# A change to a kernel

A Trainium2 kernel in Tile. Each change is traced through the code before it is run; then its result is given, and at the end why.

## The inputs

From the reference program:

~~~python
D_MODEL = 1024
BATCH = 1
SEQ = 512
DEPTH = 1
D_RNN = 1280
RNN_BLOCKS = 10
RNN_BW = D_RNN // RNN_BLOCKS
CONV_W = 4
LRU_C = 8.0
N_HEADS = 8
HEAD_DIM = 128
D_ATT = N_HEADS * HEAD_DIM
KV_RANK = 256
IDX_HEADS = 8
IDX_DIM = 64
TOPK_MAX = 256
Q_BLOCK = 128
IDX_SCALE = IDX_DIM ** -0.5 * IDX_HEADS ** -0.5
ATT_SCALE = HEAD_DIM ** -0.5
N_GROUPS = 4
EXP_PER_GROUP = 8
N_EXPERTS = N_GROUPS * EXP_PER_GROUP
TOP_K_INNER = 2
D_EXPERT = 512
MOE_BLOCK = 128
N_BRANCH = 2
EPS = 1e-6
SPLITS = (D_RNN, D_RNN, D_ATT, KV_RANK, IDX_HEADS * IDX_DIM, IDX_DIM, IDX_HEADS, N_BRANCH * D_MODEL)
D_IN = sum(SPLITS)
DEPTH_2 = 2
GRID_W = 64
NA_HEADS = 8
NA_HEAD_DIM = 64
NA_WIDTH = NA_HEADS * NA_HEAD_DIM
NA_WIN_ROWS = 8
NA_WIN_COLS = 16
NA_COL_BLOCK = NA_WIN_COLS
NA_KEY_COL_BLOCK = 2 * NA_WIN_COLS
DIFF_HEADS = 4
DIFF_HEAD_DIM = 64
DIFF_QK_WIDTH = DIFF_HEADS * 2 * DIFF_HEAD_DIM
DIFF_V_WIDTH = DIFF_HEADS * 2 * DIFF_HEAD_DIM
MLA_HEADS = 8
MLA_NOPE_DIM = 64
MLA_V_DIM = 64
def setup_inputs(seed=0):
    out = dict(first_inputs(seed))
    for name, value in second_inputs(seed + 1).items():
        if name != "x":
            out[name + "_2"] = value
    return out
def setup_inputs(seed=0):
    import zlib
    import numpy as np
    out = dict(_drawn_inputs(seed))
    spreads = {}
    factors = {'b_mod': 3.206,
     'norm1_g': 5.235,
     'conv_b': 6.79,
     'b_rg_a': 8.0,
     'b_rg_x': 8.0,
     'kv_norm_g': 8.0,
     'norm2_g': 7.306,
     'b_group': 7.373,
     'b_expert': 8.0,
     'final_g': 5.48,
     'b_gate_2': 8.0,
     'na_rpb_2': 8.0,
     'diff_lambda_2': 6.224,
     'diff_subln_g_2': 8.0,
     'mla_q_norm_g_2': 8.0,
     'mla_kv_norm_g_2': 8.0,
     'w_mla_qb_2': 5.013,
     'w_mla_kvb_2': 2.988}
    for name, (base, spread) in spreads.items():
        noise = np.random.default_rng([zlib.crc32(name.encode()), seed]).standard_normal(out[name].shape)
        drawn = base * np.exp(spread * noise) if base else spread * noise
        out[name] = __import__('jax').numpy.asarray(drawn.astype(out[name].dtype))
    for name, factor in factors.items():
        out[name] = (out[name] * factor).astype(out[name].dtype)
    return out
~~~

## The kernel

This version passes the check below. Parts that the changes do not touch are left out, as marked.

~~~python
import math
from contextlib import ExitStack
import numpy as np
import concourse.bass as bass
import concourse.tile as tile
from concourse import mybir
from concourse.bass import ds
F32 = mybir.dt.float32
F32R = mybir.dt.float32r
BF16 = mybir.dt.bfloat16
I32 = mybir.dt.int32
AF = mybir.ActivationFunctionType
OP = mybir.AluOpType
AX = mybir.AxisListType.X
PSUM = bass.MemoryType.PSUM
DRAM = bass.MemoryType.DRAM
# ... lines 17 to 22 left out
def constants():
# ... lines 24 to 37 left out
    for name, rot in (("rope8", 16), ("rope16", 32)):
# ... lines 39 to 41 left out
        cs = np.stack([np.cos(ang), np.sin(ang)], 0).astype(np.float32)
        c[name] = np.ascontiguousarray(cs.transpose(2, 0, 1, 3))
    m = np.zeros((128, 4, 32), np.float32)
    for n in range(4):
        ks = min(max(16 * n - 8, 0), 32)
        for q in range(128):
            qc = 16 * n + q // 8
            ws = min(max(qc - 8, 0), 48)
# ... lines 50 to 53 left out
def build(ctx, tc, I, out, dbg=None):
    nc = tc.nc
    V, S, G, PE = nc.vector, nc.scalar, nc.gpsimd, nc.tensor
    cp = ctx.enter_context(tc.tile_pool(name="cp", bufs=1))
    sb = ctx.enter_context(tc.tile_pool(name="sb", bufs=1))
    pp = ctx.enter_context(tc.tile_pool(name="pp", bufs=1, space=PSUM))
    dr = ctx.enter_context(tc.tile_pool(name="dr", bufs=1, space=DRAM))
    load = nc.sync.dma_start
    NB = dict(PG=24, PT=6, SG=5, SA=7, LO=4, RAW=3, WH=3, WL=3, SM=24)
    uid = [0]
    def t_(shape, dt, tag, name):
        uid[0] += 1
        return sb.tile(shape, dt, tag=tag, bufs=NB[tag], name=f"{name}_{uid[0]}")
    def pg(name, dt=F32R, shape=(128, 2, 512)):
        return t_(list(shape), dt, "PG", name)
    def pt_(name, dt=F32R, shape=(128, 2, 512)):
        return t_(list(shape), dt, "PT", name)
    def weave(*streams):
        live = [[g, n, 0] for g, n in streams]
# ... lines 73 to 96 left out
    def sa(name, w=512, dt=F32):
        return t_([128, w], dt, "SA", name)
    def sm(name, w, dt=F32):
        return t_([128, w], dt, "SM", name)
# ... lines 101 to 103 left out
    def trp(name):
        return mmp(name, "tr")
    def const(name, shape, dt=F32):
        return cp.tile(list(shape), dt, name=name)
    def f(ap):
        return ap.bitcast(F32)
    def split(hi, lo, src, eng=None):
        S.copy(hi, src)
        (eng or V).tensor_tensor(lo, src, f(hi), OP.subtract)
# ... lines 113 to 130 left out
    def columns(specs, tag):
        rows = t_([128, 128], F32, "SG", f"rows{tag}")
# ... lines 133 to 138 left out
        ps = trp(f"rowst{tag}")
# ... lines 140 to 254 left out
    class FM:
        def __init__(self, W, xs, base, end, eng=None):
# ... lines 257 to 285 left out
        def tile(self, c0, w=128, name="fm"):
            o = self.fetch(c0)
            ps = mmp(name)
            kt = len(self.xs)
            for (k0, g), raw in zip(self.kgs, self.raws):
                hi = t_([128, g, w], F32R, "WH", "wh")
                lo = t_([128, g, w], F32R, "WL", "wl")
                split(hi, lo, raw[:, :, o:o + w], self.eng)
                xs = self.xs[k0:k0 + g]
                mmk(ps[0:w, :], [((hi[:, k], lo[:, k]), (x[:, 0], x[:, 1])) for k, x in enumerate(xs)],
                    k0 == 0, k0 + g == kt)
            return ps
    class TM:
        def __init__(self, kt, W, c0, n, name="tm", lead=0, tail=0):
# ... lines 300 to 314 left out
        def piece(self, p, page=None):
            k0, k1, g1 = p
            raw = self.fetch(k0)
# ... lines 318 to 324 left out
        def prepare(self):
            if self.first is None:
                self.first = [self.piece(p) for p in self.pieces[:self.lead]]
            return self
        def run(self, xs, evac, nxt=None):
            n, kt = self.n, self.kt
            pss = [None] * 4
            def products(i, k, g, hi, lo):
                if pss[i] is None:
                    pss[i] = mmp(f"{self.name}{i}")
                tk = slice(i * 128, (i + 1) * 128)
# ... lines 336 to 357 left out
    def dense_tm_g(xs, W, c0, n, evac, name="tm", **k):
        yield from TM(len(xs), W, c0, n, name, **k).run(xs, evac)
    def lagging(gen, later, lag=1):
        for _ in gen:
# ... lines 362 to 366 left out
        for _ in dense_tm_g(*a, **k):
# ... lines 368 to 380 left out
    for i in range(4):
        sq = t_([128, 1024], F32, "WH", "sq")
        ms = sm("ms", 1)
        S.activation(sq, xt[i], AF.Square, accum_out=ms)
        V.tensor_scalar(ms, ms, 1.0 / 1024, 1e-6, OP.mult, OP.add)
        S.activation(xt[i], xt[i], AF.Copy, scale=rsqrt(ms, 1))
# ... lines 387 to 392 left out
    def mod_weights(j):
        raws = []
        k0 = 0
        while k0 < 8:
            big = PLAN[j][k0 // 2]
            g = 4 if big else 2
            raw = t_([128, g, 2, 256], F32, "RAW" if big else "PT", "raw")
# ... lines 400 to 405 left out
    def index_weights(j):
        raw = pg("qiw", F32)
# ... lines 408 to 420 left out
        ps = trp("modc")
# ... lines 422 to 437 left out
    def index_queries(j, raw):
# ... lines 439 to 441 left out
        for m in range(4):
            cs = slice(m * 128, m * 128 + 128)
# ... lines 444 to 464 left out
        S.activation(c, ps, AF.Copy, scale=r)
# ... lines 466 to 469 left out
    ps = fm.tile(4352, 72)
# ... lines 471 to 476 left out
    ps = trp("wit")
# ... lines 478 to 555 left out
        ps = fmx.tile(128 * b)
        y = sa("xc")
        S.activation(y, ps, AF.Identity, bias=col["conv_b"][:, b:b + 1], scale=col["conv_w"][:, 30 + b:31 + b])
# ... lines 559 to 572 left out
        S.activation(t, pr, AF.Sigmoid, bias=col["b_rg_a"][:, b:b + 1])
        S.activation(gx, pi, AF.Sigmoid, bias=col["b_rg_x"][:, b:b + 1])
        G.tensor_tensor(gx, gx, y, OP.mult)
        keep.append((b, t, gx))
    def rg_decay(keep):
# ... lines 578 to 589 left out
        ys = []
# ... lines 591 to 602 left out
        ps = fmg.tile(1280 + 128 * b)
        g2 = sg("g2")
        S.activation(g2, ps, AF.Square, scale=math.sqrt(0.044715))
        V.scalar_tensor_tensor(g2, g2, 1.0, ps, OP.add, OP.mult)
        S.activation(g2, g2, AF.Tanh, scale=math.sqrt(2.0 / math.pi))
# ... lines 608 to 612 left out
    def rg_lru():
        prev = []
        for g in range(6):
# ... lines 616 to 627 left out
            if g < 5:
                prev = rg_decay(keep)
# ... lines 630 to 645 left out
    def mod_rows(m0, m1):
        for m in range(m0, m1):
            a = pt_("macc", F32, (128, 1024))
            c0 = 2048 + m * 1024
            for k in range(8):
                raw = pg("raw", F32, (128, 1024))
# ... lines 652 to 658 left out
            for hf in range(2):
                cs = slice(hf * 512, hf * 512 + 512)
# ... lines 661 to 680 left out
    for l in range(2):
        tb = sg("rpb", 64)
        G.memset(tb[0:120, :], 0.0)
        load(tb[0:120, 16:47], I["na_rpb_2"][l].rearrange("h r c -> (h r) c"))
        load(P_d[l * 7680:(l + 1) * 7680].rearrange("(a b) -> a b", b=64), tb[0:120, :])
    E_d = dr.tile([8, 16 * 512 + 64], F32, name="E_d")
    zt = sg("zt", 64)
    G.memset(zt[0:8, :], 0.0)
# ... lines 689 to 692 left out
    Bd = dr.tile([16, 128, 512], F32, name="Bd")
# ... lines 694 to 698 left out
    for l in range(2):
# ... lines 700 to 704 left out
        ls = const(f"ls{l}", [128, 2])
        V.tensor_reduce(ls, lp.rearrange("p (a b) -> p a b", a=2), AX, OP.add)
        exp_small(ls, ls, 2)
        nlam = const(f"nlam{l}", [128, 1])
# ... lines 709 to 711 left out
        sgc = const(f"sgc{l}", [128, 1])
# ... lines 713 to 716 left out
    def queries(h):
        ps = fmq.tile(2560 + 128 * h)
        p = pg("qT")
        split(p[:, 0], p[:, 1], ps)
        qT[h] = p
    def gate_b():
        for d in range(10, 16):
            gate(d)
            yield
    att = []
    kv = {}
    def latent_kv(g):
        raw = t_([128, 2, 2, 256], F32, "RAW", "raw")
        for n, nm in enumerate(("w_uk", "w_uv")):
            load(raw[:, n], I[nm][0].rearrange("(k p) h d -> p k (h d)", p=128)[:, :, g * 256:g * 256 + 256])
        hi = t_([128, 2, 2, 256], F32R, "WH", "wh")
        lo = t_([128, 2, 2, 256], F32R, "WL", "wl")
        split(hi, lo, raw)
        kps, vps = [], []
        for hh in range(2):
            ps = mmp("ak")
            ks = slice(hh * 128, (hh + 1) * 128)
            mmk(ps, [((hi[:, 0, k, ks], lo[:, 0, k, ks]), (cT[k][:, 0], cT[k][:, 1])) for k in range(2)], True, True)
            p = pg("kP")
            split(p[:, 0], p[:, 1], ps)
            kps.append(p)
        for u in range(2):
            ps = mmp("av")
            for m in range(2):
                tk = slice((2 * u + m) * 128, (2 * u + m + 1) * 128)
                mmk(ps[:, m * 256:(m + 1) * 256], [((cT[k][:, 0, tk], cT[k][:, 1, tk]), (hi[:, 1, k], lo[:, 1, k]))
                                                   for k in range(2)], True, True)
            p = pg("vP")
            split(p[:, 0], p[:, 1], ps)
# ... lines 751 to 753 left out
    def att_score(h, i):
# ... lines 755 to 763 left out
        ps = trp("as")
        tk = slice(i * 128, (i + 1) * 128)
        mm3(ps[:, 0:n], (q[:, 0, tk], q[:, 1, tk]), (kP[:, 0, 0:n], kP[:, 1, 0:n]), True, True)
        if i % 2 == 0:
            Pr["bm"] = t_([128, 2, 512], F32, "LO", "bm")
# ... lines 769 to 771 left out
        mx = sm("mx", 1)
        V.tensor_reduce(mx, bm, AX, OP.max)
        V.tensor_scalar(mx, mx, -1.0, -SHIFT, OP.mult, OP.add)
        su = sm("su", 1)
        S.activation(bm, bm, AF.Sigmoid, bias=mx, accum_out=su)
# ... lines 777 to 779 left out
    def att_out(h, j):
        n = 512 - 128 * j
        b = trp("apt")
        for i in range(j, 4):
            PE.transpose(b[:, (i - j) * 128:(i - j + 1) * 128], Pr[h, i][:, j * 128:(j + 1) * 128], ident)
        pt = pt_("pt")
        split(pt[:, 0, 0:n], pt[:, 1, 0:n], b[:, 0:n])
        return lambda: att_products(h, j, pt)
    def att_products(h, j, pt):
# ... lines 789 to 792 left out
        hd = slice((h % 2) * 128, (h % 2) * 128 + 128)
        mm3(po[:, j * 128:512], (vP[j][:, 0, hd], vP[j][:, 1, hd]), (pt[:, 0, 0:n], pt[:, 1, 0:n]), j == 0, j == 3)
        if j == 3:
            p = pg("att")
            split(p[:, 0], p[:, 1], po)
# ... lines 798 to 801 left out
    for d in range(8):
        ps = fmb.tile(128 * d)
# ... lines 804 to 808 left out
        G.tensor_tensor(v, v, a, OP.add)
        p = pg("mT")
        hi, lo = (p[:, n].rearrange("p (c r) -> p r c", r=8) for n in range(2))
        split(hi, lo, v.rearrange("p (r c) -> p r c", r=8))
        mT.append(p)
    def row(name, src):
        t = pg(name, F32, (128, 1024))
        load(t, src.partition_broadcast(128))
        return t
    g1R = row("g1R", mod_d[0])
    carved = [None, 1024]
    def carve(name, shape, dt=F32):
        n = int(np.prod(shape[1:]))
        if carved[1] + n > 1024:
            carved[0], carved[1] = carve_pages.pop(0), 0
        a = carved[0][:, carved[1]:carved[1] + n]
        carved[1] += n
        if len(shape) == 3:
            a = a.rearrange("p (a b) -> p a b", b=shape[2])
        elif len(shape) == 4:
            a = a.rearrange("p (a b c) -> p a b c", b=shape[2], c=shape[3])
        return a if dt == F32 else a.bitcast(dt)
# ... lines 831 to 840 stand in the diff
        h1.append(x)
    iota = carve("iota", [128, 128])
    load(iota, I["k_iota"])
    aid = const("aid", [128, 4, 2])
    load(aid, I["k_aid"])
    trif = sg("trif", 128)
    load(trif, I["k_tri"])
    tri = const("tri", [128, 128], BF16)
    V.tensor_copy(tri, trif)
    oneb = const("oneb", [128, 128], BF16)
    V.memset(oneb, 1.0)
    sh2R = row("sh2R", mod_d[1])
    sc2R = row("sc2R", mod_d[2])
    u2_d = dr.tile([512, 1024], F32, name="u2_d")
    wge = t_([128, 8, 36], F32, "SG", "wge")
    load(wge[:, :, 0:4], I["w_group"][0].rearrange("(k p) n -> p k n", p=128))
    load(wge[:, :, 4:36], I["w_expert"][0].rearrange("(k p) n -> p k n", p=128))
    wgh = t_([128, 8, 36], F32R, "SG", "wgh")
    wgl = t_([128, 8, 36], F32R, "SG", "wgl")
    split_sb(wgh, wgl, wge)
    bge = const("bge", [36, 1])
# ... lines 862 to 866 left out
    def ev_mix(hf):
        cs = slice(hf * 512, hf * 512 + 512)
        def ev(i, ps):
            t = sg("mixt")
            V.tensor_tensor(t, ps, g1R[:, cs], OP.mult)
            V.tensor_tensor(h1[i][hf], h1[i][hf], t, OP.add)
            sts[i] = bn_part(h1[i][hf], sts.get(i), hf, 2)
            if hf == 0:
                hss[i] = pt_("u2", F32, (128, 1024))
            G.tensor_tensor(hss[i][:, cs], h1[i][hf], sc2R[:, cs], OP.mult)
            if hf:
                modulated(i)
        return ev
    def modulated(i):
        r = rms_of(bn_done(sts[i]), 1e-6)
        u = hss[i]
        for hf in range(2):
            cs = slice(hf * 512, hf * 512 + 512)
            V.scalar_tensor_tensor(u[:, cs], u[:, cs], r, sh2R[:, cs], OP.mult, OP.add)
        later.append(lambda: logits(i, u))
    def logits(i, u):
# ... lines 888 to 890 left out
        for q in range(2):
            b = trp("u2t")
            for k in range(4):
                PE.transpose(b[:, k * 128:(k + 1) * 128], u[:, (4 * q + k) * 128:(4 * q + k + 1) * 128], ident)
            p = pt_("u2T")
            split(p[:, 0], p[:, 1], b)
            for k in range(4):
                cs = slice(k * 128, k * 128 + 128)
                ks.append(((wgh[:, 4 * q + k], wgl[:, 4 * q + k]), (p[:, 0, cs], p[:, 1, cs])))
        mmk(lg[0:36, i * 128:(i + 1) * 128], ks, True, True)
    for hf in range(2):
        lagging(dense_tm_g(mT, I["w_out"][0], hf * 512, 512, ev_mix(hf), "mix", tail=3 * hf), later, 2)
    rio = carve("rio", [128, 32])
    V.tensor_scalar(rio, iota[:, 0:32], -1.0, 32.0, OP.mult, OP.add)
    lgs = sg("lgs")
    S.activation(lgs[0:36, :], lg[0:36, :], AF.Identity, bias=bge)
    ps = trp("lgt")
    for i in range(4):
        PE.transpose(ps[:, i * 36:(i + 1) * 36], lgs[0:36, i * 128:(i + 1) * 128], ident[0:36, 0:36])
    lt = carve("lt", [128, 4, 36])
    V.tensor_copy(lt, ps[:, 0:144].rearrange("p (i n) -> p i n", n=36))
    def bc(ap, n):
        return ap.unsqueeze(2).to_broadcast([128, 4, n])
    def br(ap, n):
        return ap.unsqueeze(1).to_broadcast([128, 4, n])
    def first_max(vals, n, name, oh):
        mx = carve(name + "m", [128, 4])
        V.tensor_reduce(mx, vals, AX, OP.max)
        V.tensor_tensor(oh, vals, bc(mx, n), OP.is_equal)
# ... lines 920 to 922 left out
        V.tensor_tensor(oh, oh, bc(ix, n), OP.is_equal)
# ... lines 924 to 930 left out
    V.tensor_tensor(es.rearrange("p i (g e) -> p i g e", g=4), lt[:, :, 4:36].rearrange("p i (g e) -> p i g e", g=4),
                    pen.unsqueeze(3).to_broadcast([128, 4, 4, 8]), OP.add)
# ... lines 933 to 936 left out
    ob = const("ob", [128, 4, 32], BF16)
    V.tensor_tensor(ob, oh[:, :, 0], oh[:, :, 1], OP.add)
    ps = trp("rank")
    for i in range(4):
        for k in range(i + 1):
            PE.matmul(ps[:, i * 32:(i + 1) * 32], tri if k == i else oneb, ob[:, k], start=k == 0, stop=k == i)
    for k in range(4):
        PE.matmul(ps[:, 128:160], oneb, ob[:, k], start=k == 0, stop=k == 3)
    cnt = const("cnt", [128, 1])
    V.tensor_reduce(cnt, ps[:, 128:160], AX, OP.max)
    cnti = const("cnti", [128, 1], I32)
    V.tensor_copy(cnti, cnt)
    rank = const("rank", [128, 4, 2])
    rt = sg("rt", 256).rearrange("p (i j n) -> p i j n", i=4, j=2)
    V.tensor_tensor(rt, oh, ps[:, 0:128].rearrange("p (i n) -> p i n", n=32).unsqueeze(2).to_broadcast([128, 4, 2, 32]), OP.mult)
    V.tensor_reduce(rank, rt, AX, OP.add)
    pay = const("pay", [128, 4, 2, 32], F32R)
    payg = const("payg", [128, 4, 2, 64], F32R)
    for j in range(2):
        V.tensor_tensor(pay[:, :, j], oh[:, :, j], bc(aid[:, :, j], 32), OP.mult)
    CAP = 64
    slot_tiles = [(const(f"tok{n}", [128, w], I32), const(f"ids{n}", [128, w], I32), const(f"gts{n}", [128, w]))
                  for n, w in enumerate((16, 32))]
    def halves(dst, src, paired):
# ... lines 961 to 963 left out
        return [(dst[0:CAP], s2[0:CAP, 0]), (dst[CAP:128], s2[CAP:128, 1])]
    def slots(tiles, base, paired):
        tok, ids, gt = tiles
# ... lines 967 to 970 left out
        R = pt_("R", F32R, (128, 8, 128))
        n = CAP if paired else 128
        for o in range(0, 128, n):
            V.tensor_tensor(R[:, :, o:o + n], iota[:, 0:n].unsqueeze(1).to_broadcast([128, 8, n]),
                            rb.rearrange("p i j -> p (i j)").unsqueeze(2).to_broadcast([128, 8, n]), OP.is_equal)
        ps = trp("slots")
        for m in range(8):
            PE.matmul(ps[:, 0:32], R[:, m], pay[:, m // 2, m % 2], start=m == 0, stop=m == 7)
        a = ps[:, 0:32]
        z = sg("sz", 32)
        V.tensor_scalar(z, a, 0.0, 1000000.0, OP.is_equal, OP.mult)
        V.scalar_tensor_tensor(z, z, -1.0, a, OP.add, OP.add)
        for d, s in halves(ids, z, paired):
            V.tensor_copy(d, s)
        V.tensor_scalar(tok, ids, 1, None, OP.logical_shift_right)
        def gates():
            ps = trp("slotg")
            for m in range(8):
                PE.matmul(ps[:, 0:64], R[:, m], payg[:, m // 2, m % 2], start=m == 0, stop=m == 7)
# ... lines 990 to 994 left out
        return tok, ids, gt, gates
    tok0, ids0, gt0, gates0 = slots(slot_tiles[0], 0, True)
    ge = carve("ge", [128, 4, 4])
    V.tensor_tensor(ge, gl, bc(gm, 4), OP.subtract)
    S.activation(ge, ge, AF.Sigmoid, bias=shiftc)
# ... lines 1000 to 1010 left out
    for j in range(2):
        S.activation(gate[:, :, j], ex, AF.Sigmoid, scale=1.0 - 2 * j)
        V.tensor_tensor(gate[:, :, j], gate[:, :, j], gw, OP.mult)
    gth = const("gth", [128, 4, 2], F32R)
    gtl = const("gtl", [128, 4, 2], F32R)
# ... lines 1016 to 1020 left out
    def normalizer(gcol, bcol, gvec, bvec, dst):
        gR = row("lng", gvec)
        bR = row("lnb", bvec)
        pages = []
        def norm(i, v, mv, var, later=None):
            r, nm = ln_stat(mv, var)
            if gcol is None:
                eng = V if i == 3 else G
                for cs in (slice(0, 512), slice(512, 1024)):
                    S.activation(v[:, cs], v[:, cs], AF.Identity, bias=nm, scale=r)
                    eng.tensor_tensor(v[:, cs], v[:, cs], gR[:, cs], OP.mult)
                    eng.tensor_tensor(v[:, cs], v[:, cs], bR[:, cs], OP.add)
                    load(dst(i)[:, :, cs], v[:, cs])
                return
            S.activation(v, v, AF.Identity, bias=nm, scale=r)
            if later is None:
# ... lines 1037 to 1039 left out
        def turn(i, v):
            if not pages:
                pages.extend(pg("xT") for _ in range(8))
            tk = slice(i * 128, (i + 1) * 128)
            for q in range(2):
                b = trp("xt")
                s = sg("xs")
                for k in range(4):
                    PE.transpose(b[:, k * 128:(k + 1) * 128], v[:, (4 * q + k) * 128:(4 * q + k + 1) * 128], ident)
                for k in range(4):
                    kk, c = 4 * q + k, slice(k * 128, k * 128 + 128)
                    S.activation(s[:, c], b[:, c], AF.Identity, bias=bcol[:, kk:kk + 1], scale=gcol[:, kk:kk + 1])
                    split(pages[kk][:, 0, tk], pages[kk][:, 1, tk], s[:, c])
            G.tensor_tensor(v, v, gR, OP.mult)
            G.tensor_tensor(v, v, bR, OP.add)
            load(dst(i), v)
        return norm, pages
    def with_eps(mv, eps):
        v = sm("bvr", 1)
        V.tensor_scalar(v, mv[:, 1:2], eps, None, OP.add)
# ... lines 1060 to 1066 stand in the diff
        G.memset(x, 0.0)
# ... lines 1068 to 1082 stand in the diff
        xl = pt_("xl", F32R, (128, 8, 128))
        for q in range(2):
            b = trp("xgt")
            for k in range(4):
                PE.transpose(b[:, k * 128:(k + 1) * 128], xg[:, (4 * q + k) * 128:(4 * q + k + 1) * 128], ident)
            split(xh[:, 4 * q:4 * q + 4], xl[:, 4 * q:4 * q + 4], b.rearrange("p (k n) -> p k n", n=128))
        return xh, xl
    def expert_in(W1, W3, xh, xl):
        pss = []
# ... lines 1092 to 1098 stand in the diff
                split(hi, lo, raw)
                mmk(ps, [((xh[:, 2 * q + k], xl[:, 2 * q + k]), (hi[:, k], lo[:, k])) for k in range(2)],
# ... lines 1101 to 1107 stand in the diff
        hp = pt_("hp")
# ... lines 1109 to 1115 stand in the diff
            split(hi, lo, raw)
            for m in range(2):
# ... lines 1118 to 1128 stand in the diff
        xT = pt_("xx", F32, (128, 8, 128))
        cols = xg.rearrange("p (a j) -> p j a", j=8)
        for q in range(2):
            b = trp("xgt")
            for k in range(4):
                PE.transpose(b[:, k * 128:(k + 1) * 128], cols[:, 4 * q + k], ident)
            (V.tensor_copy if q else S.copy)(xT[:, 4 * q:4 * q + 4].rearrange("p k n -> p (k n)"), b)
        return xT
    def both(ps, lhs, rhs, start, stop):
# ... lines 1138 to 1144 stand in the diff
            ps = mmp("e1")
            for q in range(4):
                ws = []
                for h in range(2):
                    raw = t_([128, 2, 512], F32, ("PG", "PG", "WH", "WL")[q], "w13")
                    load(raw, W[h][:, 2 * q:2 * q + 2])
# ... lines 1151 to 1159 stand in the diff
            PE.transpose(b[:, k * 128:(k + 1) * 128], cols[:, k], ident)
# ... lines 1161 to 1203 stand in the diff
        with tc.If(most > base):
            tok, ids, gt, gates = slots(slot_tiles[1], base, False)
            gates()
# ... lines 1207 to 1224 stand in the diff
        V.tensor_scalar(mx, mx, -scale, -SHIFT, OP.mult, OP.add)
        su = sm("su", 1)
        S.activation(dst, ps, AF.Sigmoid, bias=mx, scale=scale, accum_out=su)
        V.reciprocal(su, su)
        return su
    def p_transposed(Ps, j, name):
        b = trp(name)
        for i in range(4):
            PE.transpose(b[:, i * 128:(i + 1) * 128], Ps[i][:, j * 128:(j + 1) * 128], ident)
        p = pt_("pt")
        split(p[:, 0], p[:, 1], b)
        return p
    def rope_rows(t, sl, half, tab, nh, i0, ni):
        x1 = t[:, :, :, sl:sl + half]
        x2 = t[:, :, :, sl + half:sl + 2 * half]
        cs = tab[:, 0, i0:i0 + ni].unsqueeze(2).to_broadcast([128, ni, nh, half])
        sn = tab[:, 1, i0:i0 + ni].unsqueeze(2).to_broadcast([128, ni, nh, half])
# ... lines 1242 to 1245 left out
        V.tensor_tensor(x1, x1, cs, OP.mult)
        V.tensor_tensor(x1, x1, tmp[0], OP.subtract)
        V.tensor_tensor(x2, x2, cs, OP.mult)
        V.tensor_tensor(x2, x2, tmp[1], OP.add)
    def layer(l, xT, nav_tm, x_in, x_mid, x_out):
        w_in2 = I["w_in_2"][l]
        m_d = dr.tile([8, 128, 512], F32, name=f"m_d{l}")
        t_d = dr.tile([24, 128, 512], F32, name=f"t_d{l}")
        fq = FM(w_in2, xT, 0, 512)
        fk = FM(w_in2, xT, 512, 1024)
# ... lines 1256 to 1262 left out
        def ev_nav(i, ps):
            p = pg("nav")
            split(p[:, 0], p[:, 1], ps)
            nav[i * 128] = p
        for _ in nav_tm.run(xT, ev_nav):
            pass
        for o in (64, 192, 320):
            p = pg("nav")
# ... lines 1271 to 1275 left out
        def na_score(u, _):
            h, n2 = u // 2, u % 2
            if n2 == 0:
                if h % 2 == 0:
                    na_qk(h // 2)
                nP["bt"] = sa("nab")
# ... lines 1282 to 1284 left out
            ps = trp("nas")
            ps3 = ps.rearrange("p (n r c) -> p n r c", n=2, r=8)
            s = sa("nasm")
            s3 = s.rearrange("p (n r c) -> p n r c", n=2, r=8)
            for m in range(2):
                n = 2 * n2 + m
                ks = min(max(16 * n - 8, 0), 32)
                tk = slice(n * 128, n * 128 + 128)
                mm_stacked(ps3[:, m], q, kv[:, :, ks:ks + 32], h % 2, tk)
                off = (16, 8, 8, 0)[n]
                bv = bt.rearrange("p (r c) -> p r c", c=64)[:, :, off:off + 32]
                G.tensor_tensor(s3[:, m], bv, colmask[:, n].unsqueeze(1).to_broadcast([128, 8, 32]), OP.add)
            V.scalar_tensor_tensor(s, ps, 0.125, s, OP.mult, OP.add)
            mx = sm("mx2", 2)
            V.tensor_reduce(mx, s.rearrange("p (n k) -> p n k", n=2), AX, OP.max)
            V.tensor_scalar(mx, mx, -1.0, -SHIFT, OP.mult, OP.add)
            su = sm("su2", 2)
            for m in range(2):
                S.activation(s[:, m * 256:(m + 1) * 256], s[:, m * 256:(m + 1) * 256], AF.Sigmoid,
                             bias=mx[:, m:m + 1], accum_out=su[:, m:m + 1])
            V.reciprocal(su, su)
            P = sa("naP")
# ... lines 1307 to 1310 left out
        def na_av(u, _):
            b = trp("napt")
            for c in range(4):
                PE.transpose(b[:, c * 128:(c + 1) * 128], nP[u][:, c * 128:(c + 1) * 128], ident)
            pt = pt_("napt")
            split(pt[:, 0], pt[:, 1], b)
            return lambda: na_products(u, pt)
        def na_products(u, pt):
            h, n2 = u // 2, u % 2
            hc = slice(h * 64, h * 64 + 64)
# ... lines 1321 to 1330 left out
            if n2:
                if h % 2 == 0:
                    nP["of"] = sa("naof")
                of = nP["of"]
                S.copy(of[64 * (h % 2):64 * (h % 2) + 64], po[0:64])
                if h % 2:
                    p = pg("na_out")
                    split_sb(p[:, 0], p[:, 1], of)
                    na_out.append(p)
        fgs = [FM(w_in2, xT, 3744 + 1024 * b, 3744 + 1024 * (b + 1)) for b in range(3)]
# ... lines 1341 to 1346 left out
        def gates(b, dst, ds_=range(8)):
            for d in ds_:
                load(t_d[dst + d], gate(b, d))
                yield
        def branch(b, xs, src, mT=None):
            fb = FM(I["w_branch_2"][l, b], xs, 0, 1024)
            for d in range(8):
# ... lines 1354 to 1357 left out
                if b:
                    m = sg("ml")
                    load(m, m_d[d])
                    G.tensor_tensor(th, m, th, OP.add)
                if mT is None:
                    load(m_d[d], th)
                else:
                    p = pg("mT2")
                    split(p[:, 0], p[:, 1], th)
                    mT.append(p)
                yield
# ... lines 1369 to 1393 left out
        def df_score(h, i):
            q, kk = qk[0][h], qk[1][h]
            tk = slice(i * 128, (i + 1) * 128)
# ... lines 1397 to 1412 left out
        def df_products(h, j, pt):
# ... lines 1414 to 1418 left out
            if j == 3:
                sq = sa("dfsq")
# ... lines 1421 to 1449 left out
        def mla_project_kv(filler):
# ... lines 1451 to 1465 left out
            for i in range(4):
                PE.transpose(b[0:32, i * 128:(i + 1) * 128], krt[:, i * 32:(i + 1) * 32], ident)
            krf = sg("krf")
            S.copy(krf[64:96], b[0:32])
            krP = pg("krP")
            split_sb(krP[64:96, 0], krP[64:96, 1], krf[64:96])
            lat["krP"] = krP
            yield
        def mla_kv():
# ... lines 1475 to 1477 left out
            for tt in (1, 0):
                raw = t_([128, 2, 8, 64], F32, "RAW", "raw")
                for k in range(2):
                    load(raw[:, k], wkv[:, k, tt])
                hi = t_([128, 2, 512], F32R, "WH", "wh")
                lo = t_([128, 2, 512], F32R, "WL", "wl")
                split(hi, lo, raw.rearrange("p k h d -> p k (h d)"))
                for i in range(4):
                    ps = mmp("mkv")
                    tk = slice(i * 128, (i + 1) * 128)
                    for k in range(2):
                        if tt:
                            mm3(ps, (ckT[k][:, 0, tk], ckT[k][:, 1, tk]), (hi[:, k], lo[:, k]), k == 0, k == 1)
                        else:
                            mm3(ps, (hi[:, k, tk], lo[:, k, tk]), (ckT[k][:, 0], ckT[k][:, 1]), k == 0, k == 1)
                    if tt:
                        p = pg("mv", shape=(128, 8, 2, 64))
                        split(p[:, :, 0], p[:, :, 1], ps.rearrange("p (h d) -> p h d", d=64))
                        lat["mv"].append(p)
                    else:
                        p = pg("kf")
                        split(p[:, 0], p[:, 1], ps)
                        lat["kf"].append(p)
                yield
        def mla_q(hg):
            qbs = [pg("qb", F32, (128, 2, 384)) for _ in range(2)]
# ... lines 1504 to 1506 left out
            yield from dense_tm_g(lat["cqT"], I["w_mla_qb_2"][l], hg * 384, 384, ev_qb, "qb")
# ... lines 1508 to 1510 left out
            yield
        mla_out = []
        mP = {}
        def mla_qk(h):
            krP, kf4, qb = lat["krP"], lat["kf"], lat["qb", h // 4]
            b = trp("qbt")
            for j in range(4):
                PE.transpose(b[0:96, j * 128:(j + 1) * 128], qb[j][:, (h % 4) * 96:(h % 4 + 1) * 96], ident)
            q = pt_("mq")
            split(q[0:96, 0], q[0:96, 1], b[0:96])
            kk = pt_("mk")
# ... lines 1522 to 1524 left out
        def mla_score(h, i):
# ... lines 1526 to 1530 left out
            tk = slice(i * 128, (i + 1) * 128)
            ps = mmp("ms")
            mm3(ps, (q[0:96, 0, tk], q[0:96, 1, tk]), (kk[0:96, 0], kk[0:96, 1]), True, True)
            if i % 2 == 0:
                mP["e"] = t_([128, 2, 512], F32, "LO", "me")
            e = mP["e"][:, i % 2]
            su = softmax_row(ps, 96.0 ** -0.5, e)
            if i % 2:
                S.activation(e, e, AF.Copy, scale=su)
# ... lines 1540 to 1545 left out
        def mla_products(h, j, pt):
# ... lines 1547 to 1549 left out
            def small():
                PE.matmul(po[0:64], mv[j][:, h, 0], pt[:, 1], start=False, stop=False)
            if j:
                small()
            PE.matmul(po, mv[j][:, h].rearrange("p s d -> p (s d)"), pt[:, 0], start=j == 0, stop=j == 3)
            if j == 0:
                small()
            if j == 3:
                if h % 2 == 0:
                    mP["of"] = sa("mof")
# ... lines 1560 to 1564 left out
                if h % 2:
                    p = pg("mla_out")
# ... lines 1567 to 1570 left out
        for _ in df_project():
            pass
# ... lines 1573 to 1576 left out
        for _ in branch(2, mla_out, 8, mT):
            pass
        def residual(xs, W, src, name, norm, nxt=None):
            vs, sts, later = [], {}, []
            for i in range(4):
                v = pg("res", F32, (128, 1024))
                load(v, src[i * 128:(i + 1) * 128, :])
                vs.append(v)
            for hf in range(2):
                cs = slice(hf * 512, hf * 512 + 512)
                def ev(i, ps, cs=cs, hf=hf):
                    v = vs[i]
                    V.scalar_tensor_tensor(v[:, cs], v[:, cs], ALPHA, ps, OP.mult, OP.add)
                    sts[i] = bn_part(v[:, cs], sts.get(i), hf, 2)
                    if hf:
                        mv = bn_done(sts[i])
                        norm(i, v, mv, with_eps(mv, 1e-5), later)
                tm = TM(len(xs), W, hf * 512, 512, name, tail=4 * hf)
                lagging(tm.run(xs, ev, nxt if hf else None), later)
            return tm.next
        norm, xT = normalizer(col["ln1_g"][:, 8 * l:8 * l + 8], col["ln1_b"][:, 8 * l:8 * l + 8], I["ln1_g_2"][l], I["ln1_b_2"][l], rows_of(x_mid))
        residual(mT, I["w_out_2"][l], x_in, "mix2", norm)
        fgt = FM(I["w_ffn_in_2"][l], xT, 0, D_FF)
        fup = FM(I["w_ffn_in_2"][l], xT, D_FF, 2 * D_FF)
        hid = []
        first = fgt.early([(fgt, 0), (fup, D_FF), (fgt, 128)])
        for j in range(22):
            pgt = first.pop(0) if j < 2 else fgt.tile(128 * j)
            s = sg("ffs")
            S.activation(s, pgt, AF.Tanh, scale=0.5)
            V.scalar_tensor_tensor(s, s, 1.0, pgt, OP.add, OP.mult)
            pup = first.pop(0) if j < 1 else fup.tile(D_FF + 128 * j)
            V.scalar_tensor_tensor(s, s, 0.5, pup, OP.mult, OP.mult)
            p = (pg if j < 16 else pt_)("hid")
            split_sb(p[:, 0], p[:, 1], s)
            hid.append(p)
        norm, xT = normalizer(*((col["ln2_g"], col["ln2_b"]) if l == 0 else (None, None)), I["ln2_g_2"][l], I["ln2_b_2"][l], x_out)
        if l == 0:
# ... lines 1615 to 1636 stand in the diff
        V.tensor_scalar(v, ms, 1e-5 / 1024, 1e-11, OP.mult, OP.add)
        V.tensor_tensor(v, v, mv[:, 1:2], OP.add)
        norm(i, a, mv, v)
    xT, nav_tm = layer(0, xT, nav_tm, xres[0], xres[1], rows_of(xres[2]))
    o4 = out.rearrange("o (r c) d -> c (o r) d", r=8)
    layer(1, xT, nav_tm, xres[2], xres[3], lambda i: o4[16 * i:16 * i + 16])
_NAMES = ['x', 'c', 'w_mod', 'b_mod', 'norm1_g', 'w_in', 'conv_w', 'conv_b', 'w_rg_a', 'b_rg_a', 'w_rg_x', 'b_rg_x',
          'lru_lambda', 'kv_norm_g', 'w_uk', 'w_uv', 'w_rnn_out', 'w_att_out', 'w_out', 'norm2_g', 'w_group', 'b_group',
          'w_expert', 'b_expert', 'moe_w1', 'moe_w3', 'moe_w2', 'final_g', 'ln_in_g_2', 'ln_in_b_2', 'w_in_2', 'b_gate_2',
          'na_rpb_2', 'diff_lambda_2', 'diff_subln_g_2', 'mla_q_norm_g_2', 'mla_kv_norm_g_2', 'w_mla_qb_2',
          'w_mla_kvb_2', 'w_branch_2', 'w_out_2', 'ln1_g_2', 'ln1_b_2', 'w_ffn_in_2', 'w_ffn_out_2', 'ln2_g_2', 'ln2_b_2']
def kernel(**inputs):
    import concourse.bacc as _bacc
    from concourse.bass_utils import run_bass_kernel_spmd as _run
    nc = _bacc.Bacc("TRN2", target_bir_lowering=False, num_devices=1, dynamic_dma_scratch_size=4096)
    arrays, aps = {}, {}
    def add(key, a):
        a = np.ascontiguousarray(a)
# ... lines 1655 to 1665 left out
~~~

## The check

Each version is built for the chip and then run in the instruction-level simulator with its race detector on. The run must end, and the outputs must be finite and agree with the reference within bounds. A version can fail by a data race, a semaphore race, a deadlock, NaN or inf, wrong values, a read of memory that it has not written, or a refusal by the build. The simulator fills memory that was never written with NaN and refuses most reads of bytes that still belong to an earlier tile. Tile gives a tile its slot at its first write; tiles of one tag take their slots in the order in which the code first writes them, while other ready work may be reordered; a deadlock over slots is found when the kernel is built.

## Change 1, to the kernel above

~~~diff
--- before.py
+++ after.py
@@ -831,10 +831,11 @@
     carve_pages = [pg("carve", F32, (128, 1024))]
     for p in carve_pages:
         G.memset(p[:, 0:1], 0.0)
-    h1 = []
+    h1, h1t = [], []
     xv = I["x"][0].rearrange("(r c) d -> c r d", r=8)
     for i in range(4):
         x = t_([128, 2, 512], F32, "LO", "h1")
+        h1t.append(x.rearrange("p t n -> p (t n)"))
         x = [x[:, hf] for hf in range(2)]
         for hf in range(2):
             load(x[hf], xv[16 * i:16 * i + 16, :, hf * 512:hf * 512 + 512])
@@ -1060,7 +1061,6 @@
         return v
     def rows_of(t):
         return lambda i: t[i * 128:(i + 1) * 128, :]
-    Y_d = dr.tile([1024, 1024], F32, name="Y_d")
     NG = 2
     xgs = [pg("xg", F32, (128, 1024)) for _ in range(NG)]
     for x in xgs:
@@ -1068,15 +1068,38 @@
     def gather(tokc, xg):
         G.indirect_dma_start(out=xg, out_offset=None, in_=u2_d[:, :],
                              in_offset=bass.IndirectOffsetOnAxis(ap=tokc, axis=0), bounds_check=511, oob_is_err=False)
-    def scatter(y, idc):
-        G.indirect_dma_start(out=Y_d[:, :], out_offset=bass.IndirectOffsetOnAxis(ap=idc, axis=0), in_=y,
-                             in_offset=None, bounds_check=1023, oob_is_err=False)
     def hidden(p1, p3):
         hd = sg("hid")
         S.activation(hd, p1, AF.Tanh, scale=0.5)
         V.scalar_tensor_tensor(hd, hd, 1.0, p1, OP.add, OP.mult)
         V.scalar_tensor_tensor(hd, hd, 0.5, p3, OP.mult, OP.mult)
         return hd
+    def token_rows(tok, out):
+        V.tensor_copy(out[:, 0], tok)
+        for i in range(1, 4):
+            V.tensor_scalar(out[:, i], out[:, 0], -128.0 * i, None, OP.add)
+    def outputs(py, gtc, rows):
+        place = sa("place", 512, F32R)
+        V.tensor_tensor(place.rearrange("p (i n) -> p i n", n=128), iota[:, 0:128].unsqueeze(1).to_broadcast([128, 4, 128]),
+                        rows.unsqueeze(2).to_broadcast([128, 4, 128]), OP.is_equal)
+        y = pt_("y", F32, (128, 1024))
+        yh = pt_("yh", F32R, (128, 1024))
+        yl = pt_("yl", F32R, (128, 1024))
+        for m in range(2):
+            cs = slice(m * 512, m * 512 + 512)
+            V.scalar_tensor_tensor(y[:, cs], py[m], gtc, g2R[:, cs], OP.mult, OP.mult)
+            split(yh[:, cs], yl[:, cs], y[:, cs])
+        def combine():
+            for i in range(4):
+                for m in range(2):
+                    cs = slice(m * 512, m * 512 + 512)
+                    ps = trp("cmb")
+                    pl = place[:, i * 128:(i + 1) * 128]
+                    PE.matmul(ps, pl, yl[:, cs], start=True, stop=False)
+                    PE.matmul(ps, pl, yh[:, cs], start=False, stop=True)
+                    V.tensor_tensor(h1[i][m], h1[i][m], ps, OP.add)
+                    yield
+        return combine()
     def tokens(tokc, xg):
         gather(tokc, xg)
         xh = pt_("xh", F32R, (128, 8, 128))
@@ -1092,7 +1115,7 @@
         for W in (W1, W3):
             ps = mmp("e1")
             for q in range(4):
-                raw = pg("w13", F32)
+                raw = t_([128, 2, 512], F32, "RAW", "w13")
                 load(raw, W[q * 256:(q + 1) * 256, :].rearrange("(k p) n -> p k n", p=128))
                 hi = t_([128, 2, 512], F32R, "WH", "wh")
                 lo = t_([128, 2, 512], F32R, "WL", "wl")
@@ -1101,7 +1124,7 @@
                     q == 0, q == 3)
             pss.append(ps)
         return hidden(*pss)
-    def expert_out(hd, W2, idc, gtc):
+    def expert_out(hd, W2):
         b = trp("hdt")
         for k in range(4):
             PE.transpose(b[:, k * 128:(k + 1) * 128], hd[:, k * 128:(k + 1) * 128], ident)
@@ -1109,7 +1132,7 @@
         split(hp[:, 0], hp[:, 1], b)
         py = [mmp("e2") for _ in range(2)]
         for k in range(4):
-            raw = pg("w2r", F32, (128, 1024))
+            raw = t_([128, 1024], F32, "RAW", "w2r")
             load(raw, W2[k * 128:(k + 1) * 128, :])
             hi = t_([128, 1024], F32R, "WH", "wh")
             lo = t_([128, 1024], F32R, "WL", "wl")
@@ -1118,11 +1141,7 @@
                 cs = slice(m * 512, m * 512 + 512)
                 ks = slice(k * 128, k * 128 + 128)
                 mm3(py[m], (hp[:, 0, ks], hp[:, 1, ks]), (hi[:, cs], lo[:, cs]), k == 0, k == 3)
-        y = pt_("y", F32, (128, 1024))
-        for m in range(2):
-            S.activation(y[:, m * 512:m * 512 + 512], py[m], AF.Copy, scale=gtc)
-        G.tensor_tensor(y, y, g2R, OP.mult)
-        scatter(y, idc)
+        return py
     def pair_tokens(j):
         xg = xgs[j % NG]
         gather(tok0[:, j:j + 1], xg)
@@ -1138,7 +1157,7 @@
         for h in range(2):
             hs = slice(CAP * h, CAP * h + CAP)
             PE.matmul(ps[hs], lhs[:, hs], rhs[h], start=start, stop=stop)
-    def pair_in(j, xT):
+    def pair_in(j, xT, beside):
         pss = []
         for nm in ("moe_w1", "moe_w3"):
             W = [I[nm][0, 2 * j + h].rearrange("(p a) n -> p a n", a=8) for h in range(2)]
@@ -1151,9 +1170,19 @@
                     ws.append(raw)
                 for k in range(2):
                     both(ps, xT[:, 2 * q + k], [w[:, k] for w in ws], q + k == 0, q + k == 4)
+                next(beside, None)
             pss.append(ps)
         return hidden(*pss)
-    def pair_out(j, hd, last):
+    def pair_loads(j):
+        W = [I["moe_w2"][0, 2 * j + h].rearrange("(p a) n -> p a n", a=4) for h in range(2)]
+        ws = []
+        for k in range(4):
+            for h in range(2):
+                raw = pg("w2r", F32, (128, 1024))
+                load(raw, W[h][:, k])
+                ws.append(raw)
+        return ws
+    def pair_out(j, hd, ws):
         b = trp("hdt")
         cols = hd.rearrange("p (a j) -> p j a", j=4)
         for k in range(4):
@@ -1161,43 +1190,15 @@
         hp = sg("hp")
         S.copy(hp, b)
         py = [mmp("e2") for _ in range(2)]
-        W = [I["moe_w2"][0, 2 * j + h].rearrange("(p a) n -> p a n", a=4) for h in range(2)]
         for k in range(4):
-            ws = []
-            for h in range(2):
-                raw = pg("w2r", F32, (128, 1024))
-                load(raw, W[h][:, k])
-                ws.append(raw)
             for m in range(2):
                 cs = slice(m * 512, m * 512 + 512)
-                both(py[m], hp[:, k * 128:k * 128 + 128], [w[:, cs] for w in ws], k == 0, k == 3)
-        y = pt_("y", F32, (128, 1024))
-        gtc = gt0[:, j:j + 1]
-        for m in range(2):
-            cs = slice(m * 512, m * 512 + 512)
-            if last:
-                V.scalar_tensor_tensor(y[:, cs], py[m], gtc, g2R[:, cs], OP.mult, OP.mult)
-            else:
-                S.activation(y[:, cs], py[m], AF.Copy, scale=gtc)
-        if not last:
-            G.tensor_tensor(y, y, g2R, OP.mult)
-        scatter(y, ids0[:, j:j + 1])
+                both(py[m], hp[:, k * 128:k * 128 + 128], [w[:, cs] for w in ws[2 * k:2 * k + 2]], k == 0, k == 3)
+        return outputs(py, gt0[:, j:j + 1], rows0[:, :, j])
     def nav_weights(l):
         return TM(8, I["w_in_2"][l], 1024, 512, "nav", lead=3)
     g2R = row("g2R", mod_d[3])
-    Yv = Y_d.rearrange("(t j) d -> t j d", j=2)
     xres = [dr.tile([512, 1024], F32, name=f"xres{n}") for n in range(4)]
-    prev = None
-    xs = pair_tokens(0)
-    for j in range(17):
-        hd = None
-        if j < 16:
-            hd = pair_in(j, xs)
-        if j < 15:
-            xs = pair_tokens(j + 1)
-        if prev is not None:
-            pair_out(j - 1, prev, j == 16)
-        prev = hd
     most = nc.values_load(cnti[0:1, 0:1], min_val=0, max_val=512,
                           skip_runtime_bounds_check_because="a count of at most 512 tokens")
     def more(base):
@@ -1207,18 +1208,42 @@
             with tc.For_i(0, 32, 1) as e:
                 tk = sm("tkc", 1, I32)
                 V.tensor_copy(tk, tok[:, ds(e, 1)])
-                ic = sm("idc", 1, I32)
-                V.tensor_copy(ic, ids[:, ds(e, 1)])
                 gc = sm("gtc", 1)
                 V.tensor_copy(gc, gt[:, ds(e, 1)])
+                rows = sm("tkr", 4).rearrange("p (i n) -> p i n", n=1)
+                token_rows(tk, rows)
                 def w(nm):
                     return I[nm][0, ds(e, 1)].rearrange("o k n -> (o k) n")
                 hd = expert_in(w("moe_w1"), w("moe_w3"), *tokens(tk, xgs[0]))
-                expert_out(hd, w("moe_w2"), ic, gc)
+                for _ in outputs(expert_out(hd, w("moe_w2")), gc, rows[:, :, 0]):
+                    pass
             if base + 128 < T:
                 more(base + 128)
-    nav_tm = nav_weights(0)
-    more(CAP)
+    rows0 = const("rows0", [128, 4, 16])
+    token_rows(tok0, rows0)
+    nav_tm = None
+    beside = iter(())
+    prev = None
+    xs = pair_tokens(0)
+    for j in range(17):
+        hd = None
+        if j < 16:
+            hd = pair_in(j, xs, beside)
+        if j < 15:
+            xs = pair_tokens(j + 1)
+        if prev is not None:
+            for _ in beside:
+                pass
+            ws = pair_loads(j - 1)
+            if j == 16:
+                fgR = row("fgR", I["final_g"])
+                nav_tm = nav_weights(0)
+                more(CAP)
+            beside = pair_out(j - 1, prev, ws)
+        prev = hd
+    nav_tm.prepare()
+    for _ in beside:
+        pass
     def softmax_row(ps, scale, dst, n=512):
         mx = sm("mx", 1)
         V.tensor_reduce(mx, ps, AX, OP.max)
@@ -1615,22 +1640,12 @@
             return xT, residual(hid, I["w_ffn_out_2"][l], x_mid, "ffo", norm, nxt=lambda: nav_weights(1))
         residual(hid, I["w_ffn_out_2"][l], x_mid, "ffo", norm)
     lat0 = {}
-    nav_tm.prepare()
-    ys = [[pg("yy", F32, (128, 1024)) for _ in range(2)] for _ in range(4)]
-    for i in range(4):
-        for j in range(2):
-            load(ys[i][j], Yv[128 * i:128 * i + 128, j])
-        if i == 0:
-            fgR = row("fgR", I["final_g"])
     norm, xT = normalizer(col["ln_in_g"], col["ln_in_b"], I["ln_in_g_2"], I["ln_in_b_2"], rows_of(xres[0]))
     for i in range(4):
-        y = ys[i]
-        a = y[0]
-        (G if i else V).tensor_tensor(a, a, y[1], OP.add)
-        for hf in range(2):
-            V.tensor_tensor(a[:, hf * 512:hf * 512 + 512], a[:, hf * 512:hf * 512 + 512], h1[i][hf], OP.add)
+        a = h1t[i]
         ms = sm("ssq", 1)
-        S.activation(y[1], a, AF.Square, accum_out=ms)
+        sq = pt_("sq", F32, (128, 1024))
+        S.activation(sq, a, AF.Square, accum_out=ms)
         V.tensor_tensor(a, a, fgR, OP.mult)
         mv = bn(a, 1024)
         v = sm("msq", 1)
~~~

### Trace

1. Diff in order.
 - `h1t`: a flat [128,1024] view of each of the four "LO" tiles.
 - `Y_d`, `scatter`, `Yv` and `ys` go.
 - `token_rows` writes four shifted float copies of a token index.
 - `outputs` takes one "SA" tile (`place`) and three "PT" tiles (`y`, `yh`, `yl`). Its generator takes "tr" PSUM and adds into `h1`.
 - `expert_in` and `expert_out` move raw weights from "PG" to "RAW".
 - `pair_in` steps the generator; `pair_loads` takes eight "PG" pages ahead of `pair_out`.
 - `most`, `more` and `nav_weights(0)` change place; `rows0` is [128,4,16].
 - The tail uses `h1t[i]` and a "PT" `sq`.

2. Does the view `h1t` name the right bytes? The tile is [128,2,512]; `x[:, hf]` is columns hf*512 to hf*512+511 of the flat 1024. The tail formerly read `h1[i][hf]` at those same columns of `a`, so the flat order agrees. Both halves are loaded and then updated by `ev_mix` before any combine.

3. Are the indices right? In `slots`, z = (a==0)*1e6, then z-1+a. A real slot gives a-1, an empty one 999999; `tok` is `ids` shifted right by one, so an empty slot gives 499999. `tensor_copy` into the float tile converts int32; the skill page on VectorE gives exactness below 2^24, so 499999 and its shifts by -128, -256, -384 are exact. For token 300: rows 300, 172, 44, -84; only i=2 lies in 0..127, and column 44 is set. That is row 2*128+44. An empty slot never matches. `iota` starting at 0 fits `rio = 32 - iota`, whose values must be positive for a first-maximum search; `iota` itself was loaded whole at [128,128].

4. Does partition p of `place` match row p of `y`? `rows0[:, :, j]` is [128,4] over slots, `gt0[:, j:j+1]` is per slot, and `both` writes `ps[hs]` for slots 0..63 and 64..127. So contraction over 128 slots with `pl` [128,128] and `yl[:, cs]` [128,512] yields tokens by features, 512 fp32, one PSUM bank. All matmul operands are F32R; 0 and 1 are exact, and yh+yl restores y. The two slots of one token lie in different rows or experts, and the sums add, as the old y[0]+y[1] did.

5. Can an empty slot bring NaN into this contraction, where the scatter used to drop it? The gather is bounded, so such rows keep what `xg` held: `G.memset(x, 0.0)` covers both buffers, and later stale rows are finite u2 rows. `gt` for such a slot is a sum of zero products, so y is a finite number times zero. Zero times finite adds nothing.

6. Does the generator run out at the right time? Combine has 4*2 = 8 yields. `pair_in` calls `next` 2*4 = 8 times. Trip 0: `beside` is empty and `next(beside, None)` does nothing. Trip 1: still empty; at the end outputs of expert pair 0 are made. Trip 2: eight steps of pair 0, then the drain ends it and pair 1 follows. Trip 16: no `pair_in`; pair 14 is drained by the loop, then loads of pair 15, `more(CAP)`, and `pair_out(15)`. After `prepare`, the last drain completes pair 15. All sixteen are added before the tail reads `h1t`.

7. Do "PT" slots close into a cycle? Per trip: `xx`, y, yh, yl. At trip 8, `xx` of 9 is live, combine 6 is drained before y, yh, yl of 7 are written; at most `xx` plus three, under 6. In `more`, R is read by `gates()` before the loop. Each loop pass writes xh, xl, hp, y, yh, yl: six, with xh/xl and hp released by earlier matmuls. `place` is one of seven "SA", drained before the next.

8. "PG": 24. Held: carve, g2R, two xgs, fgR, eight `ws` = 13, while `pair_in` takes at most 8 short-lived ones more. Across the If, `ws` waits for `pair_out(15)`, and nothing in the If takes "PG" now. No wait turns back.

9. "RAW": 3 slots, now used inside the loop after `nav_weights(0)`. Would that object hold all three until `prepare`, which is written after `more`? The printed `prepare` is where `piece` and thereby `self.fetch(k0)` are called; the constructor's lines are left out. If it fetched three at once, expert weights inside the If could not get a slot. The printed lines show no such fetch, so this stays an open risk and not a finding. "WH" and "WL" are taken by `prepare` after the If, and combine uses neither.

10. PSUM: `cmb` has its own tile, started by `start=True` and ended by `stop=True`, interleaved with the e1 accumulation in another tile. The Trainium skill on PSUM clears written bits per bank and quadrant; live tiles do not share a bank, so e1 keeps its bits. `py` is read by one `scalar_tensor_tensor` per half with one PSUM input, and `V.tensor_tensor(h1, h1, ps)` also has one. No GpSimd operand is in PSUM.

11. Loop-carried `h1`: all adds are on V, on tiles made outside the loop; Tile tracks these and the back edge is a full barrier. `most` now loads before the pair loop, after `cnti` has its write.

12. Removed `Y_d` takes along its reload; nothing printed still names it, and `idc` is gone from every call. `rows0` adds 256 bytes per partition. The total cannot be formed, since the constants are partly left out.

13. Tail: `S.activation(sq, a, AF.Square)` writes a fresh "PT" tile; fgR is loaded before the If; `norm` turns and stores `a`. LO is released before later users `bm`/`me`. A dead old `y[1]` is not read.

14. Forecast: the riskiest new access is the combine over empty slots, closed by the `xgs` memset and zero gates; the remaining doubt is the unseen "RAW" hold at `nav_weights(0)`. The printed lines lead to correct sums and a run that ends.

Verdict before the run: it passes the check (chance of passing: 75 in 100).

### Result

The version deadlocked.

~~~text
DeadlockException: Deadlock detected!
Tile rb_1783_8306 (needed by I-8305, BassTileConditionalBlock from kernel.py::1205) is waiting for a slot of tag 'SG' of pool 'sb' (bufs=5); only 1 of that tag's slots is held (by hid_1747_8195), but this control-flow block can't start until as many are free as its body uses.
If the tiles on a line above must be live at the same time, raise bufs= for their tag or give some of them another tag.
  line 1677, in kernel: with tile.TileContext(nc) as tc, ExitStack() as ctx:
~~~

## Trying a fix

The message says that the If of `more` cannot start: its body wants more of the five "SG" slots than the four left free, and `hid_1747_8195` holds the fifth. That tile is pair 15's `hd`, made by `hidden` and kept in `prev`. Its last readers, the transposes in `pair_out`, are written after `more(CAP)`, into a "tr" tile that follows the `trp` tiles of `slots` in the block, so the release waits for the If and the If for the release. The change set this off by putting `more(CAP)` before that call. A repair must finish pair 15 first, combine included: `y`, `yh` and `yl` would otherwise hold three of six "PT" slots, and the body, nested blocks aside, writes seven such tiles. `nav_weights(0)` likely holds "RAW" slots, which the change gave to the expert weights, so it belongs after the If.

~~~diff
--- before.py
+++ after.py
@@ -1236,13 +1236,12 @@
                 pass
             ws = pair_loads(j - 1)
-            if j == 16:
-                fgR = row("fgR", I["final_g"])
-                nav_tm = nav_weights(0)
-                more(CAP)
             beside = pair_out(j - 1, prev, ws)
         prev = hd
-    nav_tm.prepare()
     for _ in beside:
         pass
+    fgR = row("fgR", I["final_g"])
+    more(CAP)
+    nav_tm = nav_weights(0)
+    nav_tm.prepare()
     def softmax_row(ps, scale, dst, n=512):
         mx = sm("mx", 1)
~~~

With pair 15 drained before the If, the last readers of `hid`, `hp`, `place`, `y`, `yh` and `yl` precede it, so their slots can come free without it. `fgR` stays before the If in "PG", from which the body now takes no new slot. "RAW" is clear of the later weights. The order of adds into `h1` alone changes. A remaining risk is a second shortage in the body, whose "PT" need reaches six of six in a loop pass, or an excess of space. Chance of passing: 81 in 100.

The patched version passed the check.

The run confirms that finishing pair 15 before the If, with `nav_weights(0)` moved after it, cures the deadlock for the check; the patched version was not run on a chip. It gives up that pair's combine beside `prepare`, and whatever weights `nav_weights(0)` would have begun ahead of the If. Moving `nav_weights(0)` guesses at left-out lines, and no run shows whether the patch passes without that move. "`y`, `yh` and `yl`" is false: `combine` reads `yh` and `yl`, not `y`. "Alone changes" is false: `nav_weights(0)` moves too. "A repair must finish pair 15 first" is too strong: the message also names raising `bufs=` for "SG" or giving a tile another tag, and neither was run.

## Why change 1 failed

By the message, given here for "SG", a control-flow block cannot start until as many slots of the tag are free as its body uses. Being written later does not alone bar a reader from running first. Here `b = trp("hdt")` follows the `trp` tiles of `slots` in the block, and one tag keeps code order, so the transposes likely could not move ahead. Before the change, `pair_out` for the last pair preceded `more(CAP)`.

On a chip. The build stops while the instructions are being ordered, so no program exists and nothing reaches a chip.

The trace in hindsight. No step visited "SG". Step 6 wrote down the fatal order, "loads of pair 15, `more(CAP)`, and `pair_out(15)`", but used it only to count generator steps. Step 8 saw that `ws` is held across the If, yet did not ask what else lives across it.

No step asked how many free slots the block as a whole needs. The printed `sg("sz", 32)`, the `sg("hid")` in `hidden` and the recursion `more(base + 128)`, set against the `SG=5` of `NB`, showed the pressure. Step 7 counted "PT" within one loop pass, not against what stays live outside the block.

Step 9's open doubt about "RAW" was not the failure reported. The patched version calls `nav_weights(0)` after `more(CAP)`, so the run leaves that doubt unsettled. Step 14's forecast of a run that ends was false. Step 13 also names `bm` as a later user of "LO", but the printed `bm` is written in `att_score`, in the attention that comes before `h1`; this did not cause the failure.

To carry over. When a change alters what stays live across a Tile control-flow block, or what its body uses, list every tile written before the block and last read after it, for each pool tag. Compare the slots left with how many free slots of the tag (at most its `bufs`) the block as a whole needs, nested blocks included.
